# A change to a kernel

A Trainium2 kernel in Tile. Each change is traced through the code before it is run; then its result is given, and at the end why.

## The inputs

From the reference program:

~~~python
D_MODEL = 1024
BATCH = 1
SEQ = 128
DEPTH = 1
DEC_BATCH = 1
DEC_SEQ = 1024
PAST_LEN = 128
GRID_W = 64
HEAD_DIM = 64
ATTN_WIDTH = D_MODEL // 2
N_Q_HEADS = ATTN_WIDTH // HEAD_DIM
N_KV_HEADS = N_Q_HEADS // 4
KV_GROUP = N_Q_HEADS // N_KV_HEADS
AXIS_DIM = HEAD_DIM // 2
ROPE_THETA = 10000.0
ATTN_SCALE = HEAD_DIM ** -0.5
Q_BLOCK = 128
MLSTM_WIDTH = D_MODEL - ATTN_WIDTH
MLSTM_HEADS = 4
MLSTM_DK = MLSTM_WIDTH // MLSTM_HEADS
MLSTM_DV = MLSTM_DK
CHUNK = 128
D_FF = -(-8 * D_MODEL // (3 * 256)) * 256
EPS = 1e-6
F32 = jnp.float32
SPLIT_WIDTHS = [N_Q_HEADS * HEAD_DIM, N_KV_HEADS * HEAD_DIM, N_KV_HEADS * HEAD_DIM,
                MLSTM_WIDTH, MLSTM_WIDTH, MLSTM_WIDTH, MLSTM_WIDTH, 4 * MLSTM_HEADS]
N_IN = sum(SPLIT_WIDTHS)
SPLIT_POINTS = [int(v) for v in np.cumsum(SPLIT_WIDTHS)[:-1]]
kernel_name = 'hybrid_gqa_mlstm_diffusion_step'
_drawn_inputs = setup_inputs
def setup_inputs(seed: int = 0) -> dict:
    key = jax.random.key(seed)
    ks = jax.random.split(key, 24)
    nrm = lambda k, shape, s=1.0: jax.random.normal(k, shape, F32) * s
    base_gate = jnp.array([0.0, 1.0, 0.0, 1.0], F32)[:, None] * jnp.linspace(3.0, 6.0, MLSTM_HEADS, dtype=F32)[None, :]
    return {
        'x_prompt': nrm(ks[0], (BATCH, SEQ, D_MODEL)),
        'x_sample': nrm(ks[1], (DEC_BATCH, DEC_SEQ, D_MODEL)),
        'cache_k': nrm(ks[2], (DEC_BATCH, DEPTH, PAST_LEN, N_KV_HEADS, HEAD_DIM)),
        'cache_v': nrm(ks[3], (DEC_BATCH, DEPTH, PAST_LEN, N_KV_HEADS, HEAD_DIM)),
        'state_C': nrm(ks[4], (DEC_BATCH, DEPTH, 2, MLSTM_HEADS, MLSTM_DK, MLSTM_DV), 0.1),
        'state_n': nrm(ks[5], (DEC_BATCH, DEPTH, 2, MLSTM_HEADS, MLSTM_DK), 0.1),
        'state_m': nrm(ks[6], (DEC_BATCH, DEPTH, 2, MLSTM_HEADS), 0.5),
        'c': nrm(ks[7], (DEC_BATCH, D_MODEL)),
        'c_ctx': nrm(ks[8], (D_MODEL,)),
        'w_ada': nrm(ks[9], (DEPTH, D_MODEL, 6 * D_MODEL), 0.5 * D_MODEL ** -0.5),
        'b_ada': nrm(ks[10], (DEPTH, 6 * D_MODEL), 0.02),
        'norm1_w': 1.0 + nrm(ks[11], (DEPTH, D_MODEL), 0.05),
        'w_in': nrm(ks[12], (DEPTH, D_MODEL, N_IN), D_MODEL ** -0.5),
        'gate_bias': base_gate + nrm(ks[13], (DEPTH, 4, MLSTM_HEADS), 0.1),
        'q_norm_w': 1.0 + nrm(ks[14], (DEPTH, HEAD_DIM), 0.05),
        'k_norm_w': 1.0 + nrm(ks[15], (DEPTH, HEAD_DIM), 0.05),
        'mlstm_norm_w': 1.0 + nrm(ks[16], (DEPTH, MLSTM_WIDTH), 0.05),
        'w_out': nrm(ks[17], (DEPTH, D_MODEL, D_MODEL), D_MODEL ** -0.5),
        'norm2_w': 1.0 + nrm(ks[18], (DEPTH, D_MODEL), 0.05),
        'w_gu': nrm(ks[19], (DEPTH, D_MODEL, 2 * D_FF), D_MODEL ** -0.5),
        'w_down': nrm(ks[20], (DEPTH, D_FF, D_MODEL), D_FF ** -0.5),
        'final_norm_w': 1.0 + nrm(ks[21], (D_MODEL,), 0.05),
    }
def setup_inputs(seed=0):
    import zlib
    import numpy as np
    out = dict(_drawn_inputs(seed))
    spreads = {}
    factors = {'cache_k': 8.0,
     'cache_v': 8.0,
     'state_C': 8.0,
     'state_n': 8.0,
     'state_m': 8.0,
     'q_norm_w': 8.0,
     'mlstm_norm_w': 8.0,
     'norm2_w': 3.832}
    for name, (base, spread) in spreads.items():
        noise = np.random.default_rng([zlib.crc32(name.encode()), seed]).standard_normal(out[name].shape)
        drawn = base * np.exp(spread * noise) if base else spread * noise
        out[name] = __import__('jax').numpy.asarray(drawn.astype(out[name].dtype))
    for name, factor in factors.items():
        out[name] = (out[name] * factor).astype(out[name].dtype)
    return out
~~~

## The kernel

This version passes the check below. Parts that the changes do not touch are left out, as marked.

~~~python
import math
from contextlib import ExitStack
import concourse.bass as bass
import concourse.tile as tile
from concourse import mybir
from concourse._compat import with_exitstack
F32 = mybir.dt.float32
F32R = mybir.dt.float32r
F16 = mybir.dt.float16
BF16 = mybir.dt.bfloat16
I32 = mybir.dt.int32
AF = mybir.ActivationFunctionType
ALU = mybir.AluOpType
AX = mybir.AxisListType
PSUM = bass.MemoryType.PSUM
DRAM = bass.MemoryType.DRAM
P = 128
D = 1024
KD = D // P
NB = 9
NBL = 8
TOK = NB * P
NQ = 8
NKV = 2
HD = 64
NH = 4
N_IN = 2832
D_FF = 2816
NF = D_FF // P
EPS = 1e-6
CB = 3
NCH = NB // CB
CT = CB * P
GROUPS = [(0, 4), (4, 4), (8, 4), (12, 5), (17, 5)]
LAST = [(0, 5), (5, 5), (10, 4), (14, 4), (18, 4)]
PAIRS = [(0, 1), (2, 3), (4,), (5, 6), (7, 8)]
QFIRST = [(0, 1), (2,), (3,)]
QREST = [(4,), (5,), (6,), (7,), (8,)]
@with_exitstack
def hybrid_step(ctx: ExitStack, tc: tile.TileContext, I: dict, O: dict):
# ... lines 41 to 47 left out
    def nm(s):
        uid[0] += 1
        return f"{s}_{uid[0]}"
    def weave(main, side, n_main, n_side):
        due = 0.0
        for _ in main:
            due += n_side / n_main
            while due >= 1.0:
                next(side, None)
                due -= 1.0
    def emit(gen):
        for _ in gen:
            pass
    def chain(*gens):
        for g in gens:
            for v in g:
                yield v
    def xrow(b):
        if b == 0:
            return I["x_prompt"][0]
        return I["x_sample"][0, (b - 1) * P : b * P, :]
    def yrow(b):
        if b == 0:
            return O["y_prompt"][0]
        return O["y_sample"][0, (b - 1) * P : b * P, :]
# ... lines 73 to 77 left out
    cp = ctx.enter_context(tc.tile_pool(name="cp", bufs=1, reuse_waits="tile"))
    wp = ctx.enter_context(tc.tile_pool(name="wp", bufs=1, reuse_waits="tile"))
    drp = ctx.enter_context(tc.tile_pool(name="drp", bufs=1, space=DRAM, reuse_waits="tile"))
    es_b = ExitStack()
    psum = {"mm": es_b.enter_context(tc.tile_pool(name="pB", bufs=4, space=PSUM, reuse_waits="tile"))}
    def bank():
        return psum["mm"].tile([P, 512], F32, name=nm("mm"), tag="mm")
    q_d = [drp.tile([P, 512], F32, name=f"q_d{b}") for b in range(NB)]
    hm_d = drp.tile([TOK, 512], F32, name="hm_d")
    g_d = drp.tile([2, 2, D], F32, name="g_d")
    x1_d = [drp.tile([P, D], F32, name=f"x1_d{i}") for i in range(CB)]
    ident = cp.tile([P, P], F32, name="ident")
    dma(ident, I["k_ident"])
    def transpose(out, in_, n=P):
        nc.tensor.transpose(out, in_, ident[:n, :n])
    def bc(ap, axis, shape):
        return ap.unsqueeze(axis).to_broadcast(shape)
    def rsqrt(tp, ss, n, inv, cap=24):
        v = tp.tile([P, cap], F32, name=nm("rv"), tag="rv", bufs=2)[:, :n]
        y = tp.tile([P, cap], F32, name=nm("ry"), tag="ry", bufs=2)[:, :n]
        t = tp.tile([P, cap], F32, name=nm("rt"), tag="rt", bufs=2)[:, :n]
        h = tp.tile([P, cap], I32, name=nm("rh"), tag="rh", bufs=2)[:, :n]
        dve.tensor_scalar(out=v, in0=ss, scalar1=inv, scalar2=EPS, op0=ALU.mult, op1=ALU.add)
        dve.tensor_scalar(out=h, in0=v.bitcast(I32), scalar1=1, scalar2=None, op0=ALU.logical_shift_right)
        dve.tensor_scalar(out=y.bitcast(I32), in0=h, scalar1=-1, scalar2=0x5F3759DF, op0=ALU.mult, op1=ALU.add)
        for _ in range(3):
            dve.tensor_tensor(out=t, in0=y, in1=y, op=ALU.mult)
            dve.scalar_tensor_tensor(out=t, in0=t, scalar=-0.5, in1=v, op0=ALU.mult, op1=ALU.mult)
            dve.scalar_tensor_tensor(out=y, in0=t, scalar=1.5, in1=y, op0=ALU.add, op1=ALU.mult)
        return y
    def sub(out, full, hi, eng):
        (dve if eng == "dve" else pool).tensor_tensor(out=out, in0=full, in1=hi, op=ALU.subtract)
    lo_count = [0]
    def load_piece(srcs, shape, dve_every=3):
        a, b = shape
        n = a * b
        def view(t):
            return t[:, :n].rearrange("p (a b) -> p a b", b=b)
        raw = wp.tile([P, 1024], F32, name=nm("raw"), tag="raw", bufs=2)
        hi = wp.tile([P, 1024], F32R, name=nm("whi"), tag="whi", bufs=5)
        lo = wp.tile([P, 1024], F32R, name=nm("wlo"), tag="wlo", bufs=5)
# ... lines 119 to 125 left out
    scale1 = cp.tile([P, KD, 2], F32, name="scale1")
    shift1 = cp.tile([P, KD, 2], F32, name="shift1")
    scale2 = cp.tile([P, KD, 2], F32, name="scale2")
    shift2 = cp.tile([P, KD, 2], F32, name="shift2")
    sil = cp.tile([P, KD, 2], F32, name="sil")
    bcol = cp.tile([P, 48], F32, name="bcol")
    ncol = cp.tile([P, 16], F32, name="ncol")
    vsc = cp.tile([P, 4], F32, name="vsc")
    es_a = ExitStack()
    pA = es_a.enter_context(tc.tile_pool(name="pA", bufs=4, space=PSUM, reuse_waits="tile"))
    def bankA():
        return pA.tile([P, 512], F32, name=nm("wi"), tag="wi")
    es1 = ExitStack()
    gp = es1.enter_context(tc.tile_pool(name="gp", bufs=1, reuse_waits="tile"))
    QT = gp.tile([P, 4, P], F32, name="QT")
    NM3 = gp.tile([P, 2, P], BF16, name="NM3")
    decb = gp.tile([P, P], F32, name="decb")
    maskb = gp.tile([P, 2, P], BF16, name="maskb")
    identb = gp.tile([P, P], BF16, name="identb")
    selb = gp.tile([P, 36], BF16, name="selb")
    es0 = ExitStack()
    p0 = es0.enter_context(tc.tile_pool(name="p0", bufs=1, reuse_waits="tile"))
    es_w = ExitStack()
    awp = es_w.enter_context(tc.tile_pool(name="awp", bufs=1, side="right", reuse_waits="tile"))
    crow = p0.tile([16, P], F32, name="crow")
    nc.scalar.dma_start(crow[0:8, :], I["c_ctx"].rearrange("(k p) -> k p", p=P))
    nc.scalar.dma_start(crow[8:16, :], I["c"][0].rearrange("(k p) -> k p", p=P))
    brow = p0.tile([48, P], F32, name="brow")
    nc.scalar.dma_start(brow, I["b_ada"][0].rearrange("(k p) -> k p", p=P))
    nrow = p0.tile([16, P], F32, name="nrow")
# ... lines 156 to 158 left out
    for n in range(2):
        for k in range(KD):
            aw = awp.tile([P, D], F32, name=f"aw0_{n}_{k}")
# ... lines 162 to 164 left out
    for b in range(NB):
        x_t = p0.tile([P, D], F32, name=f"x{b}")
# ... lines 167 to 170 left out
    cT = p0.tile([P, 16], F32, name="cT")
# ... lines 172 to 177 left out
    thc = p0.tile([P, 16], F32, name="thc")
# ... lines 179 to 183 left out
    def cols_from_rows(out, n, j, r2):
        ps = bank()
        for k in range(4):
            transpose(ps[:, 2 * k : 2 * k + 2], r2[:, k * P : (k + 1) * P], 2)
        dve.tensor_tensor(out=out[:, 4 * j : 4 * j + 4, :], in0=ps[:, 0:8].rearrange("p (k c) -> p k c", c=2),
                          in1=bc(bcol[:, n * KD + 4 * j : n * KD + 4 * j + 4], 2, [P, 4, 2]), op=ALU.add)
    def finish_scale(out, w0):
        dve.tensor_scalar(out=out, in0=out, scalar1=1.0, scalar2=None, op0=ALU.add)
        dve.tensor_tensor(out=out, in0=out, in1=bc(ncol[:, w0 : w0 + KD], 2, [P, KD, 2]), op=ALU.mult)
    for n, out in ((0, shift1), (1, scale1)):
# ... lines 194 to 197 left out
        for j in range(2):
            r2 = p0.tile([2, 512], F32, name=nm("r20"), tag="r20", bufs=2)
# ... lines 200 to 203 left out
    hp = ctx.enter_context(tc.tile_pool(name="hp", bufs=1, side="right", reuse_waits="tile"))
    hTh = [hp.tile([P, KD, CT], F32R, name=f"hTh{c}", tag=f"b{2 * c}") for c in range(NCH)]
    hTl = [hp.tile([P, KD, CT], F32R, name=f"hTl{c}", tag=f"b{2 * c + 1}") for c in range(NCH)]
    es_h = ExitStack()
    kvp = es_h.enter_context(tc.tile_pool(name="kvp", bufs=1, side="right", reuse_waits="tile"))
    kall = kvp.tile([P, 10, NKV, HD], F32, name="kall")
    vall = kvp.tile([P, 10, NKV, HD], F32, name="vall")
    G = kvp.tile([P, 2, P], F32, name="G")
    gbias = kvp.tile([P, 16], F32, name="gbias")
    for c in range(NCH):
        ssx = p0.tile([P, CB], F32, name=f"ssx{c}")
        for i in range(CB):
            jk = p0.tile([P, D], BF16, name=nm("jk"), tag="jk", bufs=2)
            act(jk, xs[c * CB + i], AF.Square, accum_out=ssx[:, i : i + 1])
        rs = rsqrt(p0, ssx, CB, 1.0 / D)
        for i in range(CB):
# ... lines 220 to 222 left out
            for half in range(2):
# ... lines 224 to 227 left out
                full = p0.tile([P, 4, P], F32, name=nm("full"), tag="full", bufs=3)
# ... lines 229 to 241 left out
    ones2 = cp.tile([P, 2, 2], F32R, name="ones2")
    onesf = cp.tile([P, 2, 2], F32, name="onesf")
# ... lines 244 to 247 left out
    def ada_rest(adp):
        def a2(dt=F32):
            return adp.tile([P, 512], dt, name=nm("a2"), tag="a2", bufs=5)
        for n in (2, 3, 4, 5):
            for j in range(2):
                accs = [adp.tile([P, 512], F32, name=nm("acc"), tag=f"acc{c}", bufs=1) for c in range(2)]
# ... lines 254 to 280 left out
                else:
# ... lines 282 to 284 left out
                    if n == 5:
                        dve.tensor_scalar(out=r2, in0=r2, scalar1=0.5, scalar2=None, op0=ALU.mult)
                    dma(g_d[0 if n == 2 else 1, :, j * 512 : (j + 1) * 512], r2)
            if n == 4:
                finish_scale(scale2, KD)
            yield
    def linear_tok(pieces, c0, n, evac, groups=PAIRS, new=bankA):
        for grp in groups:
            banks = [new() for _ in grp]
            for k in range(KD):
                wh, wl = pieces[k // 2]
                for ps, b in zip(banks, grp):
                    c, i = divmod(b, CB)
                    sl = slice(i * P, (i + 1) * P)
                    ah, al = hTh[c][:, k, sl], hTl[c][:, k, sl]
# ... lines 300 to 311 left out
    for j in range(4):
        rows = w_in[2 * j * P : (2 * j + 2) * P, :].rearrange("(a p) n -> p a n", p=P)
        kvg.append(load_piece([
            (lambda v: v[:, :, 0:256], rows[:, :, 512:768]),
            (lambda v: v[:, :, 256:272], rows[:, :, 2816:2832]),
        ], (2, 272), 2))
    def evac_kvg(b, ps):
        bi = 9 if b == 0 else b - 1
        nc.scalar.copy(kall[:, bi], ps[:, 0:128].rearrange("p (h d) -> p h d", d=HD))
        nc.scalar.copy(vall[:, bi], ps[:, 128:256].rearrange("p (h d) -> p h d", d=HD))
        dve.tensor_tensor(
            out=Gv[:, :, :, 4 * b : 4 * b + 4],
            in0=ps[:, 256:272].rearrange("p (d t h) -> p d t h", d=2, t=2),
            in1=gbias.rearrange("p (d t h) -> p d t h", d=2, t=2), op=ALU.add)
    emit(linear_tok(kvg, 0, 272, evac_kvg))
    def gate_work(mlp):
        def g1(name, dt=F32, rows=P):
            return mlp.tile([P, P + 1], dt, name=name, tag="cs", bufs=18)[0:rows, 0:P]
        one = g1("one")
        dve.memset(one, 1.0)
        m0 = g1("m0", rows=1)
        dma(m0[:, 0:8], I["state_m"].rearrange("a b d h -> (a b) (d h)"))
        for d in range(2):
# ... lines 335 to 349 left out
        ga, gb_, gc, gd = g1("ga"), g1("gb"), g1("gc"), g1("gd")
        act(ga, fT, AF.Abs)
        act(ga, ga, AF.Exp, scale=-1.0)
        dve.tensor_scalar(out=gb_, in0=ga, scalar1=1.0, scalar2=None, op0=ALU.add)
        act(gc, gb_, AF.Ln)
        act(gd, gc, AF.Exp, scale=-1.0)
        dve.scalar_tensor_tensor(out=ga, in0=gb_, scalar=1.0, in1=ga, op0=ALU.subtract, op1=ALU.subtract)
        dve.tensor_tensor(out=ga, in0=ga, in1=gd, op=ALU.mult)
# ... lines 358 to 367 left out
        ends = g1("ends")[:, 0:2]
        for i, t in enumerate((bs, cm)):
            dve.tensor_copy(ends[0:64, i : i + 1], t[0:64, 127:128])
            dve.tensor_copy(ends[64:128, i : i + 1], t[64:128, 0:1])
# ... lines 372 to 375 left out
        transpose(ps[0:1, P : 2 * P], ends[:, 1:2])
        be, ae = g1("be", rows=1), g1("ae", rows=1)
        dve.tensor_copy(be, ps[0:1, 0:P])
        dve.tensor_copy(ae, ps[0:1, P : 2 * P])
        d0 = g1("d0", rows=1)
        Me = g1("Me", rows=1)
        Mp = g1("Mp", rows=1)
        sm = g1("sm", rows=1)
        for t in (d0, Me, Mp, sm):
            dve.memset(t, 0.0)
        def blk(t, d, lo, hi):
            return t[:, d * 64 + 4 * lo : d * 64 + 4 * hi]
        def blkh(t, d, h):
            v = t[:, d * 64 : d * 64 + 36].rearrange("p (b h) -> p b h", h=4)[:, 1:9, h]
            return v if d == 0 else v[:, ::-1]
        dve.tensor_copy(blk(d0, 0, 2, 9), blk(be, 0, 1, 8))
        dve.tensor_copy(blk(d0, 1, 1, 8), blk(be, 1, 2, 9))
# ... lines 393 to 402 left out
        for d in range(2):
            dma(O["new_state_m"][0, 0, d : d + 1, :], blk(sm, d, 0, 1))
        dec = g1("dec", rows=1)
        dve.tensor_tensor(out=dec, in0=Mp, in1=Me, op=ALU.subtract)
        act(dec, dec, AF.Exp)
        for _ in range(8):
            yield
# ... lines 410 to 419 left out
        NM = g1("NM")
        dve.tensor_scalar(out=NM, in0=cm, scalar1=-1.0, scalar2=None, op0=ALU.mult)
        qw_, qi_, qe_ = g1("qw_"), g1("qi_"), g1("qe_")
        act(qw_, ai, AF.Exp, bias=nMe)
        act(qi_, NM, AF.Exp, bias=mcol[:, 0:1])
        dve.tensor_tensor(out=qe_, in0=NM, in1=bs, op=ALU.subtract)
        act(qe_, qe_, AF.Exp)
        parts = [g1(f"nmp{i}", BF16) for i in range(3)]
        dve.tensor_copy(parts[0], NM)
# ... lines 429 to 436 left out
        ps = bank()
        for i, t in enumerate((ai, qw_, qi_, qe_)):
            transpose(ps[:, i * P : (i + 1) * P], t)
        dve.tensor_copy(QT, ps.rearrange("p (t x) -> p t x", t=4))
        yield
    def square_pieces(src):
        return [load_piece([(full_view, src[2 * j * P : (2 * j + 2) * P, :].rearrange("(a p) n -> p a n", p=P))], (2, 512))
                for j in range(4)]
    def norm_rope(qp, cc, ss, x, nb, nh, w, rb):
        skip = nb - (rb[1] - rb[0])
        n = nb * nh
        sq = qp.tile([P, 1024], F32, name=nm("nr0"), tag="nr0", bufs=1)[:, 0 : n * HD].rearrange("p (h d) -> p h d", d=HD)
        xf = x.rearrange("p b h d -> p (b h) d")
        act(sq, xf, AF.Square)
        ssum = qp.tile([P, 20], F32, name=nm("nrs"), tag="nrs", bufs=2)[:, :n]
        dve.tensor_reduce(out=ssum, in_=sq, axis=AX.X, op=ALU.add)
        r = rsqrt(qp, ssum, n, 1.0 / HD)
        pool.tensor_tensor(out=xf, in0=xf, in1=bc(r, 2, [P, n, HD]), op=ALU.mult)
        if skip:
# ... lines 456 to 458 left out
        t2 = qp.tile([P, 1024], F32, name=nm("nr1"), tag="nr0", bufs=1)[:, 0 : n * HD].rearrange("p (b h d) -> p b h d", b=nb, d=HD)
        for i, b in enumerate(range(rb[0], rb[1])):
            s4 = ss[:, b, :].rearrange("p (a f) -> p a f", a=2)
            x4 = x[:, skip + i].rearrange("p h (a f) -> p h a f", a=2)
            t4 = t2[:, skip + i].rearrange("p h (a f) -> p h a f", a=2)
            for f in range(2):
                dve.tensor_tensor(
# ... lines 466 to 470 left out
        pool.tensor_tensor(out=x[:, skip:], in0=x[:, skip:], in1=bc(cc[:, rb[0] : rb[1], :], 2, [P, m, nh, HD]), op=ALU.mult)
        dve.tensor_tensor(out=x[:, skip:], in0=x[:, skip:], in1=t2[:, skip:], op=ALU.add)
    def k_work(qp, cc, ss, kw):
        norm_rope(qp, cc, ss, kall[:, 9:10], 1, NKV, kw, (0, 0))
# ... lines 475 to 480 left out
        qone = qp.tile([1, P], F32, name="qone")
        dve.memset(qone, 1.0)
        vm = qp.tile([P, 4], F32, name="vm")
# ... lines 484 to 488 left out
        v1 = qp.tile([1, 4], F32, name="v1")
# ... lines 490 to 500 left out
    def evac_q(qp, cc, ss, qw):
        held = {}
        def evac(b, ps):
            grp = next(g for g in QFIRST + QREST if b in g)
            if b == grp[0]:
                held["t"] = qp.tile([P, 2, NQ, HD], F32, name=nm("qraw"), tag="qraw", bufs=2)
            qr = held["t"]
            nc.scalar.copy(qr[:, b - grp[0]], ps.rearrange("p (h d) -> p h d", d=HD))
            if b == grp[-1]:
                nb = len(grp)
                norm_rope(qp, cc, ss, qr[:, 0:nb], nb, NQ, qw, (max(grp[0], 1) - 1, grp[-1]))
                for i, bb in enumerate(grp):
                    dma(q_d[bb], qr[:, i].rearrange("p h d -> p (h d)"))
        return evac
    mlp = es1.enter_context(tc.tile_pool(name="mlp", bufs=1, reuse_waits="tile"))
    mwh = mlp.tile([P, 512], F32, name="mwh")
    dma(mwh, I["mlstm_norm_w"][0:1, :].to_broadcast([P, 512]))
    dve.tensor_scalar(out=mwh, in0=mwh, scalar1=0.5, scalar2=None, op0=ALU.mult)
    def qcol(i, d, b, h):
        c = d * 64 + b * 4 + h
        return QT[:, i, c : c + 1]
    MB = 9
    def head_pieces(h):
        pieces = []
        for j in range(4):
            rows = w_in[2 * j * P : (2 * j + 2) * P, 768:2816].rearrange("(a p) (t g n) -> p a t g n", p=P, t=4, g=NH)
            pieces.append(load_piece(
                [((lambda v, a=a: v[:, a, :].rearrange("p (t n) -> p t n", t=4)), rows[:, a, :, h, :]) for a in range(2)],
                (2, 512)))
        return pieces
    def head_project(h, st):
        pieces = head_pieces(h)
        st["q"] = [None] * NCH
        st["b"] = [None] * NB
        def evac(b, ps):
            kt = mlp.tile([P, P], F32, name=nm("kt"), tag="kt", bufs=MB)
            act(kt, ps[:, 0:P], AF.Copy, scale=P ** -0.5)
            va = mlp.tile([P, P + 1], F32, name=nm("va"), tag="va", bufs=MB)
            dve.tensor_copy(va[:, 0:P], ps[:, P : 2 * P])
            pool.memset(va[:, P : P + 1], 1.0)
            th = mlp.tile([P, P], F32, name=nm("th"), tag="th", bufs=2)
            act(th, ps[:, 2 * P : 3 * P], AF.Tanh, scale=0.5)
            so = mlp.tile([P, P], F32, name=nm("so"), tag="so", bufs=MB)
            dve.scalar_tensor_tensor(out=so, in0=th, scalar=1.0, in1=mwh[:, h * P : (h + 1) * P], op0=ALU.add, op1=ALU.mult)
            pt = bank()
            transpose(pt[:, 0:P], kt)
            kT = mlp.tile([P, P], F32, name=nm("kT"), tag="kT", bufs=MB)
            nc.scalar.copy(kT, pt[:, 0:P])
            st["b"][b] = (kT, kt, va, so)
        def q_group(cs):
# ... lines 551 to 558 left out
            for ps, c in zip(banks, cs):
                qT = mlp.tile([P, CT], F32, name=nm("qT"), tag="qTm", bufs=2 * NCH)
                dve.tensor_copy(qT, ps[:, 0:CT])
                st["q"][c] = qT
        yield from q_group((0, 1))
        yield from q_group((2,))
        yield from linear_tok(pieces, P, 3 * P, evac)
    def head_mlstm(h, st):
        blocks = st["b"]
        states = {}
        for d in range(2):
            order = list(range(1, NB)) if d == 0 else list(range(NBL, 0, -1))
            c0 = mlp.tile([P, P + 1], F32, name=nm("cs"), tag="cs", bufs=18)
            dma(c0[:, 0:P], I["state_C"][0, 0, d, h])
            dma(c0[:, P : P + 1], I["state_n"][0, 0, d, h].rearrange("(p o) -> p o", o=1))
            states[d, order[0]] = c0
            def weighted(b):
                wv = mlp.tile([P, P + 1], F32, name=nm("wv"), tag="wv", bufs=2)
                dve.tensor_scalar(out=wv, in0=blocks[b][2], scalar1=qcol(1, d, b, h), scalar2=None, op0=ALU.mult)
                return wv
# ... lines 579 to 581 left out
            for j, b in enumerate(seq):
# ... lines 583 to 585 left out
                if j + 2 < NBL:
                    ahead.append(weighted(seq[j + 2]))
                cn = mlp.tile([P, P + 1], F32, name=nm("cs"), tag="cs", bufs=18)
                if b == 0:
                    dve.tensor_copy(cn, pc[:, 0 : P + 1])
                    dma(O["new_state_C"][0, 0, d, h], cn[:, 0:P])
                    dma(O["new_state_n"][0, 0, d, h].rearrange("(p o) -> p o", o=1), cn[:, P : P + 1])
                else:
                    col = d * 64 + b * 4 + h
                    dve.scalar_tensor_tensor(out=cn, in0=states[d, b], scalar=decb[:, col : col + 1], in1=pc[:, 0 : P + 1],
# ... lines 596 to 598 left out
        hm = mlp.tile([P, NB, P], F32, name=nm("hm"), tag="hm", bufs=1)
        ssh = mlp.tile([P, NB], F32, name=nm("ssh"), tag="ssh", bufs=1)
        def weights(b):
            qTb = st["q"][b // CB][:, b % CB * P : (b % CB + 1) * P]
            pd = bank()
            mm(pd[:, 0:P], blocks[b][0], qTb, start=True, stop=True)
# ... lines 605 to 607 left out
            dt = mlp.tile([P, 2, P], F32, name=nm("dt"), tag="dt", bufs=2)
            for d in range(2):
                act(dt[:, d], pd[:, (d + 1) * P : (d + 2) * P], AF.Exp, bias=qcol(0, d, b, h))
            sd = mlp.tile([P, 2, P], F32, name=nm("sd"), tag="sd", bufs=2)
            dve.tensor_tensor(out=sd, in0=bc(pd[:, 0:P], 1, [P, 2, P]), in1=dt, op=ALU.mult)
# ... lines 613 to 615 left out
        for b in range(NB):
            qTb, sd = ahead.pop(0)
            _, _, va, so = blocks[b]
            nu = mlp.tile([P, 2, P + 1], F32, name=nm("nu"), tag="nu", bufs=2)
            if b + 1 < NB:
                ahead.append(weights(b + 1))
            yield
            if b > 0:
# ... lines 624 to 626 left out
                it = mlp.tile([P, 2, P + 1], F32, name=nm("it"), tag="it", bufs=1)
                for d in range(2):
                    act(it[:, d], pm[:, d * 256 : d * 256 + P + 1], AF.Copy, scale=qcol(2, d, b, h))
            yield
            pn = bank()
# ... lines 632 to 634 left out
            if b > 0:
                dve.tensor_tensor(out=nu, in0=pnv, in1=it, op=ALU.add)
            else:
                dve.tensor_copy(nu, pnv)
            dn = mlp.tile([P, 2], F32, name=nm("dn"), tag="dn", bufs=3)
# ... lines 640 to 647 left out
            jk = mlp.tile([P, P], BF16, name=nm("jkh"), tag="jkh", bufs=1)
            act(jk, hm[:, b, :], AF.Square, accum_out=ssh[:, b : b + 1])
            pool.tensor_tensor(out=hm[:, b, :], in0=hm[:, b, :], in1=so, op=ALU.mult)
            yield
        r = rsqrt(mlp, ssh, NB, 1.0 / P)
        pool.tensor_tensor(out=hm, in0=hm, in1=bc(r, 2, [P, NB, P]), op=ALU.mult)
        dma(hm_d[:, h * P : (h + 1) * P].rearrange("(b p) n -> p b n", p=P), hm)
        yield
    def beside(*sides):
        due = [0.0] * len(sides)
        while True:
            for i, (g, rate) in enumerate(sides):
                due[i] += rate
                while due[i] >= 1.0:
                    next(g, None)
                    due[i] -= 1.0
            yield
    es_r = ExitStack()
    ada = ada_rest(es_r.enter_context(tc.tile_pool(name="adp", bufs=1, side="right", reuse_waits="tile")))
    sts = [{} for _ in range(NH)]
    gates = gate_work(mlp)
    weave(head_project(0, sts[0]), beside((gates, 0.55), (ada, 0.4)), 56, 56)
    emit(gates)
    scan = head_mlstm(0, sts[0])
    weave(head_project(1, sts[1]), beside((scan, 1.1), (ada, 0.4)), 56, 56)
    emit(scan)
    scan = head_mlstm(1, sts[1])
    weave(head_project(2, sts[2]), beside((scan, 1.1), (ada, 0.55)), 56, 56)
    emit(scan)
    emit(ada)
    es_r.close()
    es_r = ExitStack()
    qp = es_r.enter_context(tc.tile_pool(name="qp", bufs=1, side="right", reuse_waits="tile"))
    qw = qp.tile([P, HD], F32, name="qw")
    kw = qp.tile([P, HD], F32, name="kw")
# ... lines 683 to 685 left out
    def tables(w):
        cc = qp.tile([P, NBL, HD], F32, name=nm("cc"), tag="cc")
        ss = qp.tile([P, NBL, HD], F32, name=nm("ss"), tag="ss")
        dma(cc, I["k_cos"].rearrange("(b p) d -> p b d", p=P))
        dma(ss, I["k_sin"].rearrange("(b p) d -> p b d", p=P))
        pool.tensor_tensor(out=cc, in0=cc, in1=bc(w, 1, [P, NBL, HD]), op=ALU.mult)
        s5 = ss.rearrange("p b (a g f) -> p b a g f", a=2, g=2)
        w4 = w.rearrange("p (a g f) -> p a g f", a=2, g=2)
        for g in range(2):
            pool.tensor_tensor(out=s5[:, :, :, g], in0=s5[:, :, :, g], in1=bc(w4[:, :, 1 - g], 1, [P, NBL, 2, 16]), op=ALU.mult)
        return cc, ss
    cc, ss = tables(kw)
    kwork = k_work(qp, cc, ss, kw)
    scan = head_mlstm(2, sts[2])
    weave(head_project(3, sts[3]), beside((scan, 1.1), (kwork, 0.3)), 56, 56)
    emit(scan)
    emit(kwork)
    scan = head_mlstm(3, sts[3])
    cc, ss = tables(qw)
    w_q = square_pieces(w_in[:, 0:512])
    ev_q = evac_q(qp, cc, ss, qw)
    weave(linear_tok(w_q, 0, 512, ev_q, QFIRST), scan, 24, 66)
    emit(scan)
    es1.close()
    es_a.close()
    es_b.close()
    big = [hp.tile([P, KD * CT], F32R, name=f"kst{kv}", tag=f"b{kv}") for kv in range(NKV)]
    kst = [t[:, 0 : 2 * (NB + 1) * P].rearrange("p (t n) -> p t n", t=2) for t in big]
    mix_spare = [t[:, 2 * (NB + 1) * P :].rearrange("p (k x) -> p k x", k=4) for t in big]
    def key_stacks():
        for grp in ((0, 1, 2, 3), (4, 5, 6, 7), (8, 9)):
            cs = slice(grp[0] * P, (grp[-1] + 1) * P)
            n = len(grp) * P
            ps = bank()
            for j, i in enumerate(grp):
                transpose(ps[:, j * P : (j + 1) * P], kall[:, i].rearrange("p h d -> p (h d)"))
            for kv in range(NKV):
# ... lines 723 to 731 left out
    ap = ctx.enter_context(tc.tile_pool(name="ap", bufs=1, reuse_waits="tile"))
    ap2 = ctx.enter_context(tc.tile_pool(name="ap2", bufs=1, reuse_waits="tile"))
    es_b = ExitStack()
    psum["mm"] = es_b.enter_context(tc.tile_pool(name="pB0", bufs=2, space=PSUM, reuse_waits="tile"))
    psum["S"] = es_b.enter_context(tc.tile_pool(name="pS0", bufs=2, space=PSUM, reuse_waits="tile"))
    psum["po"] = None
    vs = ap.tile([P, 10, NKV, 2, HD], F16, name="vs")
# ... lines 739 to 743 left out
    def attention(c, oT, done):
        late = []
        for i in range(CB):
            b = c * CB + i
            nk = 1 if b == 0 else NB
            qr = ap.tile([P, NQ, HD], F32, name=nm("qr"), tag="qr", bufs=1)
            nc.scalar.dma_start(qr.rearrange("p h d -> p (h d)"), q_d[b])
            qT = ap.tile([P, NQ, P], F32R, name=nm("qT"), tag="qT", bufs=1)
# ... lines 752 to 763 left out
            for h in range(NQ):
                kv = h // 4
                if h % 2 == 0:
                    phT = ap2.tile([P, 2, NB, P], F16, name=nm("phT"), tag="phT", bufs=2)
                    plT = ap2.tile([P, 2, NB, P], F16, name=nm("plT"), tag="plT", bufs=2)
                pr = ap2.tile([P, 3, CT], F32, name=nm("pr"), tag="pr", bufs=2)
                ph = ap2.tile([P, 3, CT], F16, name=nm("ph"), tag="ph", bufs=2)
                pl = ap2.tile([P, 3, CT], F16, name=nm("pl"), tag="pl", bufs=2)
                st = ap.tile([P, 4], F32, name=nm("st"), tag="st", bufs=4)
                if b == 0:
                    prv, phv, plv = pr[:, 0:1, 0:P], ph[:, 0:1, 0:P], pl[:, 0:1, 0:P]
                    parts, w, c0 = 1, P, NB * P
                else:
                    prv, phv, plv = pr, ph, pl
                    parts, w, c0 = 3, CT, 0
                S = psum["S"].tile([P, 3, 512], F32, name=nm("S"), tag="S")
# ... lines 780 to 783 left out
                dve.tensor_reduce(out=st[:, 0:1], in_=Sv, axis=AX.XY, op=ALU.max, negate=True)
                act(prv, Sv, AF.Exp, bias=st[:, 0:1], accum_out=st[:, 1:2])
                dve.reciprocal(st[:, 2:3], st[:, 1:2])
                dve.tensor_scalar(out=st[:, 3:4], in0=st[:, 2:3], scalar1=2.0 ** 14, scalar2=None, op0=ALU.mult)
                act(prv, prv, AF.Copy, scale=st[:, 3:4])
                dve.tensor_copy(phv, prv)
                sub(plv, prv, phv, "pool")
# ... lines 791 to 793 left out
                yield
                if late and h % 2 == 1:
                    late.pop()()
                    yield
                if h % 2 == 1:
                    def values(phT=phT, plT=plT, kv=kv, nk=nk, b=b, i=i, j=h // 2):
                        po = psum["po"].tile([P, 512], F32, name=nm("po"), tag="po") if psum["po"] else bank()
                        for n in range(nk):
                            vi = 9 if b == 0 else n
                            v = vs[:, vi, kv].rearrange("p t d -> p (t d)")
                            mm(po[:, 0:256], v, phT[:, :, n, :], start=(n == 0), stop=False)
                            mm(po[:, 0:256], v, plT[:, :, n, :], start=False, stop=(n == nk - 1))
                        ol = ap2.tile([64, 256], F32, name=nm("ol"), tag="ol", bufs=1)
                        act(ol, po[64:128, 0:256], AF.Copy, scale=vsc[64:128, 1:2])
                        for g in range(2):
                            dve.scalar_tensor_tensor(out=oT[64 * g : 64 * g + 64, j, i * P : (i + 1) * P],
                                                     in0=po[0:64, g * P : (g + 1) * P], scalar=vsc[0:64, 1:2],
                                                     in1=ol[:, g * P : (g + 1) * P], op0=ALU.mult, op1=ALU.add)
                        if j == 3:
                            done.add(i)
                    late.append(values)
        late.pop()()
        yield
    def new_oT():
        return ap2.tile([P, 4, CT], F32, name=nm("oT"), tag="oT", bufs=1)
    oT = new_oT()
    done = set()
    att = attention(0, oT, done)
    weave(linear_tok(w_q, 0, 512, ev_q, QREST, bank), chain(key_stacks(), att), 40, 11)
    es_r.close()
    es_h.close()
    ft = ctx.enter_context(tc.tile_pool(name="ft", bufs=1, side="right", reuse_waits="tile"))
    fp = ctx.enter_context(tc.tile_pool(name="fp", bufs=1, side="right", reuse_waits="tile"))
    def a_tiles():
        return (hp.tile([P, KD, CT], F32R, name=nm("aTh"), tag="b2"),
                hp.tile([P, KD, CT], F32R, name=nm("aTl"), tag="b3"))
    def new_x1(c):
        x1 = hp.tile([P, CB, D], F32, name=nm("x1"), tag=f"b{4 + c % 2}")
        for i in range(CB):
            dma(x1[:, i, :], xrow(c * CB + i) if c < 2 else x1_d[i])
        return [x1[:, i, :] for i in range(CB)]
    def gate_bc(idx, c, n):
        cs = slice(n * 512, (n + 1) * 512)
        gl = ft.tile([P, 512], F32, name=nm("gl"), tag="gl", bufs=1)
        dma(gl, g_d[idx, 1:2, cs].to_broadcast([P, 512]))
        if c > 0:
            return lambda b: gl
        gx = ft.tile([P, 512], F32, name=nm("gx"), tag="gx", bufs=1)
        dma(gx, g_d[idx, 0:1, cs].to_broadcast([P, 512]))
        return lambda b: gx if b == 0 else gl
    def t2():
        return ft.tile([P, 512], F32, name=nm("t2"), tag="t2", bufs=3)
    def add_gated(x1, ps, g, n):
        cs = slice(n * 512, (n + 1) * 512)
        t = t2()
        dve.tensor_tensor(out=t, in0=ps, in1=g, op=ALU.mult)
        dve.tensor_tensor(out=x1[:, cs], in0=x1[:, cs], in1=t, op=ALU.add)
    def three_blocks(lhs, pieces, nk, done):
        for grp in ((0,), (1, 2)):
# ... lines 853 to 864 left out
    def out_pieces(half):
        ws = []
        for n in range(2):
            pieces = []
            for j in range(2):
                r0 = half * 512 + 2 * j * P
                rows = w_out[r0 : r0 + 2 * P, n * 512 : (n + 1) * 512].rearrange("(a p) n -> p a n", p=P)
                pieces.append(load_piece([(full_view, rows)], (2, 512)))
            ws.append(pieces)
        return ws
    def out_gates():
        gs = []
        for n in range(2):
            gl = ft.tile([P, 512], F32, name=nm("gl"), tag=("gl", "gx")[n], bufs=1)
            dma(gl, g_d[0, 1:2, n * 512 : (n + 1) * 512].to_broadcast([P, 512]))
            gs.append(gl)
        return gs
    def out_block(ws, n, th, tl):
        ps = bank()
        for k in range(4):
            wh, wl = ws[n][k // 2]
            mm(ps, th[:, k], wh[:, k % 2, :], start=(k == 0), stop=False)
            mm(ps, th[:, k], wl[:, k % 2, :], start=False, stop=False)
            mm(ps, tl[:, k], wh[:, k % 2, :], start=False, stop=(k == 3))
        return ps
    def prefill(x1s, gs, gx):
        ath, atl = a_tiles()
        ws = out_pieces(1)
        def load_hm(b):
            if b == NB:
                return None
            hm = t2()
            dma(hm, hm_d[b * P : (b + 1) * P, :])
            return hm
        ahead = load_hm(0)
        for b in range(NB):
            c, i = divmod(b, CB)
            s = b % 6
            th, tl = (t[:, s // 3 * 4 : s // 3 * 4 + 4, s % 3 * P : (s % 3 + 1) * P] for t in (ath, atl))
# ... lines 904 to 911 left out
            for n in range(2):
                cs = slice(n * 512, (n + 1) * 512)
                ps = out_block(ws, n, th, tl)
                g = gx[n] if b == 0 else gs[n]
                if c < 2:
                    add_gated(x1s[c][i], ps, g, n)
                else:
                    xt = t2()
                    dma(xt, xrow(b)[:, cs])
                    t = t2()
                    dve.tensor_tensor(out=t, in0=ps, in1=g, op=ALU.mult)
                    dve.tensor_tensor(out=xt, in0=xt, in1=t, op=ALU.add)
                    dma(x1_d[i][:, cs], xt)
                yield
    def attn_out(c, a, oT, gs, gx=None, ready=None, then=None):
        ws = None
        x1 = a["x1"]
        a["rs"] = []
        for i in range(CB):
            while ready is not None and i not in ready:
                yield False
            b = c * CB + i
            if gx is None and i != 1:
                t = ap.tile([P, NQ, P], F32R, name=nm("mx"), tag="qT", bufs=1)
                th, tl = t[:, 0:4], t[:, 4:8]
            else:
                th, tl = mix_spare
            o = oT[:, :, i * P : (i + 1) * P]
            nc.scalar.copy(th, o)
            sub(tl, o, th.bitcast(F32), "dve")
            yield True
            ws = ws or out_pieces(0)
            for n in range(2):
                ps = out_block(ws, n, th, tl)
                add_gated(x1[i], ps, gx[n] if b == 0 else gs[n], n)
                yield True
            a["rs"].append(stats(x1, i))
            if then is not None and i > 0:
                yield from then(i - 1)
        if then is not None:
            yield from then(CB - 1)
    def stats(x1, i):
        s1 = fp.tile([P, 1], F32, name=nm("s1"), tag="s1", bufs=3)
        jk = ft.tile([P, D], BF16, name=nm("jk"), tag="t2", bufs=3)
        act(jk, x1[i], AF.Square, accum_out=s1)
        return rsqrt(fp, s1, 1, 1.0 / D, 1)
    def norm2(c, a, i):
        x1 = a["x1"][i]
        if "h2" not in a:
            a["h2"] = a_tiles()
        th, tl = a["h2"]
        r = a["rs"][i]
        cnd = 0 if c * CB + i == 0 else 1
        for half in range(2):
            y = t2() if half else fp.tile([P, 512], F32, name=nm("y"), tag="y", bufs=1)
            act(y, x1[:, half * 512 : (half + 1) * 512], AF.Copy, scale=r)
            ps = bank()
            for j in range(4):
                transpose(ps[:, j * P : (j + 1) * P], y[:, j * P : (j + 1) * P])
            full = fp.tile([P, 4, P], F32, name=nm("fl"), tag="fl", bufs=1)
            for j in range(4):
                k = half * 4 + j
                dve.tensor_scalar(
                    out=full[:, j, :], in0=ps[:, j * P : (j + 1) * P],
                    scalar1=scale2[:, k, cnd : cnd + 1], scalar2=shift2[:, k, cnd : cnd + 1],
                    op0=ALU.mult, op1=ALU.add)
            oh = th[:, half * 4 : half * 4 + 4, i * P : (i + 1) * P]
            nc.scalar.copy(oh, full)
            sub(tl[:, half * 4 : half * 4 + 4, i * P : (i + 1) * P], full, oh.bitcast(F32), "dve")
            yield True
    def gate_up(a, f0, nf):
        th, tl = a["h2"]
        acts = a["act"] = []
        for f in range(f0, f0 + nf):
            pg, pu = bank(), bank()
            for off, ps in ((0, pg), (D_FF, pu)):
                src = w_gu[:, off + f * P : off + (f + 1) * P].rearrange("(k p) n -> p k n", p=P)
                wh, wl = load_piece([(full_view, src)], (KD, P))
                for k in range(KD):
                    mm(ps[:, 0:CT], wh[:, k, :], th[:, k, :], start=(k == 0), stop=False)
                    mm(ps[:, 0:CT], wh[:, k, :], tl[:, k, :], start=False, stop=False)
                    mm(ps[:, 0:CT], wl[:, k, :], th[:, k, :], start=False, stop=(k == KD - 1))
                yield
            tn = fp.tile([P, CT], F32, name=nm("tn"), tag="tn", bufs=2)
            act(tn, pg[:, 0:CT], AF.Tanh, scale=0.5)
            dve.scalar_tensor_tensor(out=tn, in0=tn, scalar=1.0, in1=pu[:, 0:CT], op0=ALU.add, op1=ALU.mult)
            dve.tensor_tensor(out=tn, in0=tn, in1=pg[:, 0:CT], op=ALU.mult)
            hl = fp.tile([P, 2, CT], F32R, name=nm("hl"), tag="hl", bufs=5)
            ah, al = hl[:, 0], hl[:, 1]
            nc.scalar.copy(ah, tn)
            sub(al, tn, ah.bitcast(F32), "pool")
            acts.append((ah, al))
    def down(c, a, f0, nf, n):
        g = gate_bc(1, c, n)
        acts = a["act"]
        pieces = []
        for j in range(0, nf, 2):
            m = min(2, nf - j)
            rows = w_down[(f0 + j) * P : (f0 + j + m) * P, n * 512 : (n + 1) * 512].rearrange("(a p) n -> p a n", p=P)
            pieces.append(load_piece([(full_view, rows)], (m, 512)))
        yield from three_blocks(
            lambda k, i: (acts[k][0][:, i * P : (i + 1) * P], acts[k][1][:, i * P : (i + 1) * P]),
            pieces, nf, lambda i, ps: add_gated(a["x1"][i], ps, g(c * CB + i), n))
    def finish(c, a):
        x1 = a["x1"]
        fw = []
        for n in range(2):
            fw.append(ft.tile([P, 512], F32, name=nm("fw"), tag=("gl", "gx")[n], bufs=1))
            dma(fw[n], I["final_norm_w"][n * 512 : (n + 1) * 512].rearrange("(o n) -> o n", o=1).to_broadcast([P, 512]))
        for i in range(CB):
            r = stats(x1, i)
            for n in range(2):
                v = x1[i][:, n * 512 : (n + 1) * 512]
                dve.scalar_tensor_tensor(out=v, in0=v, scalar=r, in1=fw[n], op0=ALU.mult, op1=ALU.mult)
            dma(yrow(c * CB + i), x1[i])
            yield
    def down_last(c, a, f0, nf):
        gs, ws = [], []
        for n in range(2):
            pieces = []
            for j in range(0, nf, 2):
                rows = w_down[(f0 + j) * P : (f0 + j + 2) * P, n * 512 : (n + 1) * 512].rearrange("(a p) n -> p a n", p=P)
                pieces.append(load_piece([(full_view, rows)], (2, 512)))
            ws.append(pieces)
            gl = ft.tile([P, 512], F32, name=nm("gl"), tag=("gl", "gx")[n], bufs=1)
            dma(gl, g_d[1, 1:2, n * 512 : (n + 1) * 512].to_broadcast([P, 512]))
            gs.append(gl)
        for i in range(CB):
            sl = slice(i * P, (i + 1) * P)
            for n in range(2):
                ps = bank()
                for k in range(nf):
                    wh, wl = ws[n][k // 2]
                    ah, al = a["act"][k][0][:, sl], a["act"][k][1][:, sl]
                    mm(ps, ah, wh[:, k % 2, :], start=(k == 0), stop=False)
                    mm(ps, ah, wl[:, k % 2, :], start=False, stop=False)
                    mm(ps, al, wh[:, k % 2, :], start=False, stop=(k == nf - 1))
                cs = slice(n * 512, (n + 1) * 512)
                t = t2()
                dve.tensor_tensor(out=t, in0=ps, in1=gs[n], op=ALU.mult)
                dve.tensor_tensor(out=a["x1"][i][:, cs], in0=a["x1"][i][:, cs], in1=t, op=ALU.add)
            yield
    cur, nxt = {}, {}
    cur["x1"], nxt["x1"] = new_x1(0), new_x1(1)
    gs = out_gates()
    gx = []
    gx_all = wp.tile([P, D], F32, name="gx_all", tag="raw", bufs=2)
    dma(gx_all, g_d[0, 0:1, :].to_broadcast([P, D]))
    for n in range(2):
        gx.append(gx_all[:, n * 512 : (n + 1) * 512])
    oT0 = oT
    side = chain(prefill((cur["x1"], nxt["x1"]), gs, gx),
                 attn_out(0, cur, oT0, gs, gx, done, lambda i: norm2(0, cur, i)))
    for k, _ in enumerate(att):
        for _ in range(1):
            if next(side, None) is False:
                break
    es_b.close()
    for name, bufs in (("mm", 4), ("po", 1), ("S", 1)):
        psum[name] = ctx.enter_context(tc.tile_pool(name="p3" + name, bufs=bufs, space=PSUM, reuse_waits="tile"))
    while len(cur.get("rs", ())) < CB:
        next(side)
    oT = new_oT()
    att = attention(1, oT, set())
    for _ in side:
        next(att)
    def groups(c, a, lst):
        for f0, nf in lst:
            yield from gate_up(a, f0, nf)
            yield from down(c, a, f0, nf, 0)
            yield from down(c, a, f0, nf, 1)
    def previous(c, a):
        if c > 0:
            emit(finish(c - 1, a["prev"]))
            yield
        if c == 1:
            a["next"]["x1"] = new_x1(2)
            yield
    cur["next"] = nxt
    for c in range(NCH):
        if c + 1 < NCH:
            main = groups(c, cur, GROUPS[:-1])
            for _ in range(4):
                next(main)
            weave(main, chain(previous(c, cur), att), 62, 44)
            emit(att)
            emit(attn_out(c + 1, nxt, oT, out_gates()))
            f0, nf = GROUPS[-1]
            emit(gate_up(cur, f0, nf))
            n2 = chain(*[norm2(c + 1, nxt, i) for i in range(CB)])
            weave(chain(down(c, cur, f0, nf, 0), down(c, cur, f0, nf, 1)), n2, 8, 6)
            emit(n2)
            if c + 2 < NCH:
                oT = new_oT()
                att = attention(c + 2, oT, set())
            nxt["prev"] = cur
            cur = nxt
            nxt = cur["next"] = {}
        else:
            main = groups(c, cur, LAST[:-1])
            for _ in range(4):
                next(main)
            weave(main, previous(c, cur), 8, 3)
            emit(main)
            emit(gate_up(cur, *LAST[-1]))
            fin = finish(c, cur)
            for _ in down_last(c, cur, *LAST[-1]):
                next(fin, None)
TC_OPTS = dict(schedule_with_timeline_sim=True)
_INS = ["x_prompt", "x_sample", "cache_k", "cache_v", "state_C", "state_n", "state_m", "c", "c_ctx",
        "w_ada", "b_ada", "norm1_w", "w_in", "gate_bias", "q_norm_w", "k_norm_w", "mlstm_norm_w",
        "w_out", "norm2_w", "w_gu", "w_down", "final_norm_w"]
_OUTS = [("y_prompt", (1, 128, 1024)), ("y_sample", (1, 1024, 1024)), ("new_cache_k", (1, 1, 128, 2, 64)),
         ("new_cache_v", (1, 1, 128, 2, 64)), ("new_state_C", (1, 1, 2, 4, 128, 128)),
         ("new_state_n", (1, 1, 2, 4, 128)), ("new_state_m", (1, 1, 2, 4))]
def _constants():
# ... lines 1128 to 1136 left out
    for ids in (t // grid, t % grid):
        ang = ids.astype(f)[:, None] * inv
        cos.append(np.concatenate([np.cos(ang), np.cos(ang)], 1))
        sin.append(np.concatenate([-np.sin(ang), np.sin(ang)], 1))
    sel = np.zeros((P, 36), f)
    sel[np.arange(108), np.arange(108) % 36] = 1.0
    return {"k_sel": sel, "k_ident": np.eye(P, dtype=f), "k_mask": mask.astype(f),
            "k_cos": np.concatenate(cos, 1).astype(f), "k_sin": np.concatenate(sin, 1).astype(f)}
def kernel(**inputs):
    import numpy as _np
    import concourse.bacc as _bacc
    from concourse.bass_utils import run_bass_kernel_spmd as _run
    nc = _bacc.Bacc("TRN2", target_bir_lowering=False, num_devices=1)
    arrays, ins, outs = {}, {}, {}
    host = {n: inputs[n] for n in _INS}
    host.update(_constants())
    for name, a in host.items():
        a = _np.ascontiguousarray(a)
        arrays[f"in_{name}_dram"] = a
        ins[name] = nc.dram_tensor(f"in_{name}_dram", a.shape, mybir.dt.from_np(a.dtype), kind="ExternalInput").ap()
    for name, shape in _OUTS:
        outs[name] = nc.dram_tensor(f"out_{name}_dram", shape, F32, kind="ExternalOutput").ap()
# ... lines 1159 to 1163 left out
~~~

## The check

Each version is built for the chip and then run in the instruction-level simulator with its race detector on. The run must end, and the outputs must be finite and agree with the reference within bounds. A version can fail by a data race, a semaphore race, a deadlock, NaN or inf, wrong values, a read of memory that it has not written, or a refusal by the build. The simulator fills memory that was never written with NaN and refuses most reads of bytes that still belong to an earlier tile. Tile gives a tile its slot at its first write; tiles of one tag take their slots in the order in which the code first writes them, while other ready work may be reordered; a deadlock over slots is found when the kernel is built. The race detector takes semaphore waits and drains, with what follows from them, as order. Queue order serves between TensorE's matmuls and transposes, except in the row-tile case below; on another engine it does not order a compute instruction's write after an earlier compute instruction's read, whatever the distance. It also counts as data races, when nothing orders them, two engines on one PSUM bank and 32-partition quadrant, reads included; two matmuls from different row tiles of one tiling mode into one bank and quadrant; and two Pool instructions in which different Q7 cores both read or both write the same 16 partitions, the cores being counted from each operand's start partition. A wait on an engine's compute instruction covers its earlier compute instructions. Most reads of SBUF or PSUM bytes last written under another tensor's name are refused, padding included.

## Change 1, to the kernel above

~~~diff
--- before.py
+++ after.py
@@ -945,16 +945,21 @@
                 ps = out_block(ws, n, th, tl)
                 add_gated(x1[i], ps, gx[n] if b == 0 else gs[n], n)
                 yield True
-            a["rs"].append(stats(x1, i))
-            if then is not None and i > 0:
-                yield from then(i - 1)
+            if then is not None:
+                a["rs"] += stats(x1[i : i + 1])
+                if i > 0:
+                    yield from then(i - 1)
         if then is not None:
             yield from then(CB - 1)
-    def stats(x1, i):
-        s1 = fp.tile([P, 1], F32, name=nm("s1"), tag="s1", bufs=3)
-        jk = ft.tile([P, D], BF16, name=nm("jk"), tag="t2", bufs=3)
-        act(jk, x1[i], AF.Square, accum_out=s1)
-        return rsqrt(fp, s1, 1, 1.0 / D, 1)
+        else:
+            a["rs"] = stats(x1)
+    def stats(rows):
+        s1 = fp.tile([P, CB], F32, name=nm("s1"), tag="s1", bufs=3)
+        for i, x in enumerate(rows):
+            jk = ft.tile([P, D], BF16, name=nm("jk"), tag="t2", bufs=3)
+            act(jk, x, AF.Square, accum_out=s1[:, i : i + 1])
+        r = rsqrt(fp, s1[:, 0 : len(rows)], len(rows), 1.0 / D, CB)
+        return [r[:, i : i + 1] for i in range(len(rows))]
     def norm2(c, a, i):
         x1 = a["x1"][i]
         if "h2" not in a:
@@ -1018,8 +1023,9 @@
         for n in range(2):
             fw.append(ft.tile([P, 512], F32, name=nm("fw"), tag=("gl", "gx")[n], bufs=1))
             dma(fw[n], I["final_norm_w"][n * 512 : (n + 1) * 512].rearrange("(o n) -> o n", o=1).to_broadcast([P, 512]))
+        rs = stats(x1) if c + 1 < NCH else None
         for i in range(CB):
-            r = stats(x1, i)
+            r = rs[i] if rs else stats(x1[i : i + 1])[0]
             for n in range(2):
                 v = x1[i][:, n * 512 : (n + 1) * 512]
                 dve.scalar_tensor_tensor(out=v, in0=v, scalar=r, in1=fw[n], op0=ALU.mult, op1=ALU.mult)
@@ -1090,12 +1096,13 @@
     cur["next"] = nxt
     for c in range(NCH):
         if c + 1 < NCH:
-            main = groups(c, cur, GROUPS[:-1])
+            main = groups(c, cur, GROUPS[:3])
             for _ in range(4):
                 next(main)
-            weave(main, chain(previous(c, cur), att), 62, 44)
+            weave(main, chain(previous(c, cur), att), 44, 44)
             emit(att)
             emit(attn_out(c + 1, nxt, oT, out_gates()))
+            emit(groups(c, cur, GROUPS[3:-1]))
             f0, nf = GROUPS[-1]
             emit(gate_up(cur, f0, nf))
             n2 = chain(*[norm2(c + 1, nxt, i) for i in range(CB)])
~~~

### Trace

1. The hunks, in order.
 - `attn_out`: with `then` given, `a["rs"] += stats(x1[i : i + 1])` per block. Without it, `a["rs"] = stats(x1)` once after the loop.
 - `stats(rows)`: `s1` becomes [P, 3], `rsqrt` gets n = len(rows) and cap = CB, and a list of one-column slices is returned. Tags: fp `s1`, `rv`, `ry`, `rt`, `rh`, and ft `t2` for `jk`.
 - `finish`: `rs = stats(x1)` for c = 0 and 1, per-row stats for c = 2.
 - Main loop: `GROUPS[:3]` woven 44 to 44 with attention, then `attn_out`, then `GROUPS[3:-1]`, then the last group.

2. `attn_out` with `then` (chunk 0 only). `a["rs"] = []` is set on entry.
 - i = 0: `+=` appends one slice.
 - i = 1: a second slice is appended, then norm2(0) reads rs[0].
 - i = 2: a third is appended, then norm2(1), and norm2(2) after the loop.
 - `ry` has bufs=2. The third write needs the slot of rs[0], whose readers, the two `act(y, ..., scale=r)` of norm2(0), come earlier in the code. The outside test `len(cur.get("rs", ())) < CB` still reaches 3, since each call returns one element. The yields are the same in number and place, so `for _ in side: next(att)` advances attention as before.

3. `attn_out` without `then` (chunks 1 and 2). Does the statement after the last yield run? `emit` drives the generator to its end, so the `else` runs before the generator stops. `x1` is the three-slice list from `new_x1`, and all six `add_gated` calls have been written by then, so each `act(jk, x, AF.Square, ...)` reads finished rows. norm2 then indexes rs[0..2], all in one tile.

4. Contents of `stats`. For three rows, `accum_out=s1[:, i : i + 1]` writes columns 0, 1 and 2, and `rsqrt` reads `s1[:, 0:3]`. For one row, only column 0 is written and only `s1[:, 0:1]` is read.
 - In `rsqrt` each tile is [P, 3] cut to `[:, :n]`. `v`, `h`, `y` and `t` are each written over n columns before being read, so stale or NaN columns are never touched.
 - The returned `r[:, i : i + 1]` is [P, 1] fp32 starting at 0, 4 or 8 bytes past the tile's start. That is element aligned, and a legal pointer operand both for the ScalarE `scale=r` and for the DVE `scalar=r`; the Trainium skill's ScalarE page allows a per-partition scale operand.
 - The arithmetic is per column, so the values equal the one-column version.

5. Slots over the program, in `ry` first-write order: three from chunk 0's `attn_out`, one from chunk 1's, then finish(0), chunk 2's `attn_out`, finish(1), and three from finish(2).
 - Chunk 1's batch takes the slot of the second tile, read by norm2(1), which is already written. finish(0) takes the third tile's slot, read by norm2(2).
 - Chunk 2's batch takes the slot of chunk 1's batch, last read by n2 of iteration c = 0, earlier in the code. finish(1) follows finish(0), also consumed.
 - In finish(2), the first single takes the slot of chunk 2's batch, read in n2 of c = 1. The third single waits for the first single's readers, the scaling of `x1[0]`. Those wait for `fw`, which waits in tags `gl` and `gx` for the `gs` tiles to be read by the last adds of `down_last`. Those adds read `ps`, `gs` and `x1[2]`, and they precede the third stats. Could that be circular? No: the adds need no `ry` slot.
 - `s1` has three slots, and its readers finish inside `rsqrt`.

6. Tag `t2` (3 × 2048 bytes). `jk` is [P, 1024] BF16, 2048 bytes, the same as [P, 512] F32. Three `jk` tiles in a row have no reader beyond their own `act`, so each releases as soon as written. A batched finish needs no later `t2` tile. No hold arises.

7. `finish` for c = 0 and 1. The three squares are written before any in-place scaling, so the statistics see unscaled rows. `rs[i] if rs` tests a list of three, which is true. For c = 2, `rs` is None and `stats(x1[i : i + 1])[0]` runs only after the i-th step of `down_last`. Batching there would have read unfinished rows; the condition `c + 1 < NCH` excludes it.

8. Main loop counts. `gate_up` yields twice per f. The body of `three_blocks` is left out, but the old 62 checks with 4 yields per down: 2·17 + 4·2·4 − 4 = 62. For `GROUPS[:3]`: 2·12 + 3·2·4 − 4 = 44. So `due` rises by exactly 1.0 per trip and the side is advanced once each time. Any rest of attention is finished by `emit(att)`.
 - `previous` sits first in the chain. At c = 1 its two steps run at main's 5th and 6th yields, inside the first group's eight gate_up yields. Hence `new_x1(2)` is made before `attn_out(2, nxt, ...)` reads `a["x1"]`.

9. Is every FFN group still done once? `GROUPS[:3]`, `GROUPS[3:-1]` = [(17, 5)] minus the last: the list has five entries, so `[3:-1]` is [(12, 5)], and `GROUPS[-1]` is (17, 5). The first wording of this step misnamed the slice; (12, 5) is right, and features 0 to 21 are each covered once.

10. Order around the moved `attn_out`. It reads `oT` after `emit(att)` and updates nxt's `x1`, not cur's. Group (12, 5) reads cur's `h2` (tags b2, b3), and nxt's `a_tiles()` is made only in norm2, after the last gate_up.
 - Gates: the preceding down's `gl` (and `gx` at c = 0) is read before `out_gates` refills the tags, and the next `gate_bc` takes them after `add_gated`.
 - Weights: `out_pieces(0)` holds 4 of 5 `whi`/`wlo` slots until the third block, and the gate_up pieces of group (12, 5) come later in order, so they wait on work written earlier.
 - `hl`: five tiles of group (12, 5) follow the downs of group (8, 4), and the last group's five follow the downs of (12, 5).
 - `mx` uses tag `qT` after attention's last `qT`, and `mix_spare` is next used by chunk 2's `attn_out`. `oT` is reallocated only after the last group.

11. PSUM. `mm` 4 banks, `po` 1, `S` 3 banks: 8 in all, unchanged. Banks are taken in code order: `out_block` uses one at a time, `gate_up` two.

12. SBUF in bytes per partition for the late phase, from printed tiles: hp 6·12288 = 73728; wp 8192 + 2·20480 = 49152; cp about 1184; ap 5120 + 2048 + 4096 + 128 = 11392; ap2 18432 + 9216 + 9216 + 1024 + 6144 = 44032; ft 10240; fp 2048 + 2048 + 3072 + 15360 + 96 + 256 = 22880. The sum is 212608 against about 212,800, so only about 200 remain. Does the growth fit? Tiles are padded to 32 bytes per partition, so 4 and 12 bytes both take 32 and growth is zero. Even unpadded it would be 3·8 + 8·8 = 88 bytes.

13. Weighing. No step leaves a fault. The riskiest new access is norm2's read of the batched `r` columns, held across two FFN groups; it is closed by `ry` having no other first write between chunk c+1's batch and its n2. The second is the batched finish, closed by `if c + 1 < NCH`. The forecast is that the version ends cleanly with the right values.

Verdict before the run: it passes the check (chance of passing: 91 in 100).

### Result

The version passed the check.

## Why change 1 passed

A near version read memory that it had not written, or went out of bounds:

~~~text
RuntimeError: Attempt to read data for sbuf tensor aTh_1565_6877 (id: 1280) accessed memory that's potentially conflicting with
  - aTh_1315_5678 (line 828, id: 1093)
~~~

From that version to this one:

~~~diff
--- before.py
+++ after.py
@@ -947,11 +947,11 @@
                 yield True
             if then is not None:
-                a["rs"].append(stats(x1[i : i + 1])[0])
-        if then is None:
-            a["rs"] = stats(x1)
-            if then is not None and i > 0:
-                yield from then(i - 1)
+                a["rs"] += stats(x1[i : i + 1])
+                if i > 0:
+                    yield from then(i - 1)
         if then is not None:
             yield from then(CB - 1)
+        else:
+            a["rs"] = stats(x1)
     def stats(rows):
         s1 = fp.tile([P, CB], F32, name=nm("s1"), tag="s1", bufs=3)
~~~

The place most easily broken is block-wise filling of chunk 0's `h2` tiles. `norm2(c, a, i)` writes only columns `i * P : (i + 1) * P` of `th` and `tl`, while `gate_up` reads all 384 through `th[:, k, :]`. All three calls must therefore run.

In chunk 0 they come only from `attn_out`: `if i > 0: yield from then(i - 1)` gives blocks 0 and 1, and `yield from then(CB - 1)` gives block 2. Later chunks get theirs from the explicit `n2` chain.

The near version put `yield from then(i - 1)` under `if then is None`, guarded by `then is not None`, so it never ran. Only block 2 was written. The message names a read of `aTh_1565_6877` on bytes still belonging to `aTh_1315_5678`. Likely these are chunk 0's `h2` and the tile of `prefill`, both `aTh` tiles of tag `b2`, with the reader in `gate_up`.

The deciding rule, stated by the check and shown in the message, refuses most reads of bytes that still belong to an earlier tile.

The batched statistics hold too: `rsqrt` works per column over `[:, :n]`, and `if c + 1 < NCH` keeps chunk 2's finish row by row.

On a chip. No chip run of this version is shown, and a pass in the simulator leaves that open.

The trace in hindsight. Step 2 decided it: it ran i = 0, 1, 2 and placed norm2(0), norm2(1) and norm2(2), of which the near version lost the first two, though step 13 ranked the held `r` columns as riskier. One false wording: step 9's "[3:-1] = [(17, 5)] minus the last"; the slice is `[(12, 5)]`, as that step then says. The counts 62, 44, 8 banks, 212608 and 88 recount correctly. Step 8 leans on `three_blocks`, which is left out, taking 4 yields from the weave constants; step 12 sums printed tiles only, so its total may be short. The pass settles the slot order of `ry` and the space doubt in the build and simulator.

To carry over. When a per-block call that fills one slice of a tile is moved between branches, trace which branch each caller takes and count that every slice is written before the whole tile is read.
